# A change to a kernel

A Trainium2 kernel in raw Bass. Each change is traced through the code before it is run; then its result is given, and at the end why.

## The inputs

From the reference program:

~~~python
D_MODEL = 2048
BATCH = 1
SEQ = 256
DEPTH = 2
N_MIXERS = 2
HEAD_DIM = 128
N_QK_HEADS = D_MODEL // HEAD_DIM
N_V_HEADS = 2 * N_QK_HEADS
QK_DIM = N_QK_HEADS * HEAD_DIM
V_DIM = N_V_HEADS * HEAD_DIM
GDN_CONV_DIM = 2 * QK_DIM + V_DIM
GDN_PROJ_DIM = GDN_CONV_DIM + V_DIM + 4 * N_V_HEADS
SHORT_CONV_WIDTH = 5
CHUNK = 64
CONF_WIDTH = 31
FFN_HIDDEN = (8 * D_MODEL + 3 * 256 - 1) // (3 * 256) * 256
N_GDN_LAYERS = (DEPTH + 1) // 2
N_CONF_LAYERS = DEPTH // 2
RMS_EPS = 1e-6
LN_EPS = 1e-5
L2_EPS = 1e-6
kernel_name = "hybrid_gdn_conformer_encoder"
_drawn_inputs = setup_inputs
def setup_inputs(seed: int = 0) -> dict:
    key = jax.random.key(seed)
    ks = iter(jax.random.split(key, 32))
    f32 = jnp.float32
    nrm = lambda shape, s: jax.random.normal(next(ks), shape, f32) * s
    D = D_MODEL
    dt = jnp.exp(jax.random.uniform(next(ks), (N_GDN_LAYERS, 2, N_V_HEADS), f32,
                                    float(np.log(1e-3)), float(np.log(1e-1))))
    return {
        "x": nrm((BATCH, SEQ, D), 1.0),
        "c": nrm((BATCH, D), 1.0),
        "ada_w": nrm((DEPTH, D, 6 * D), 0.5 * D ** -0.5),
        "ada_b": nrm((DEPTH, 6 * D), 0.02),
        "norm_w": 1.0 + nrm((DEPTH, 4, D), 0.1),
        "gdn_in_w": nrm((N_GDN_LAYERS, D, GDN_PROJ_DIM), D ** -0.5),
        "gdn_conv_w": nrm((N_GDN_LAYERS, SHORT_CONV_WIDTH, GDN_CONV_DIM), SHORT_CONV_WIDTH ** -0.5),
        "gdn_A_log": jnp.log(jax.random.uniform(next(ks), (N_GDN_LAYERS, 2, N_V_HEADS), f32, 1.0, 16.0)),
        "gdn_dt_bias": dt + jnp.log(-jnp.expm1(-dt)),
        "gdn_norm_w": 1.0 + nrm((N_GDN_LAYERS, HEAD_DIM), 0.1),
        "gdn_out_w": nrm((N_GDN_LAYERS, V_DIM, D), V_DIM ** -0.5),
        "cf_pw1_w": nrm((N_CONF_LAYERS, D, 2 * D), D ** -0.5),
        "cf_pw1_b": nrm((N_CONF_LAYERS, 2 * D), 0.02),
        "cf_dw_w": nrm((N_CONF_LAYERS, CONF_WIDTH, D), CONF_WIDTH ** -0.5),
        "cf_dw_b": nrm((N_CONF_LAYERS, D), 0.02),
        "cf_ln_w": 1.0 + nrm((N_CONF_LAYERS, D), 0.1),
        "cf_ln_b": nrm((N_CONF_LAYERS, D), 0.02),
        "cf_pw2_w": nrm((N_CONF_LAYERS, D, D), D ** -0.5),
        "cf_pw2_b": nrm((N_CONF_LAYERS, D), 0.02),
        "ffn_in_w": nrm((DEPTH, D, 2 * FFN_HIDDEN), D ** -0.5),
        "ffn_out_w": nrm((DEPTH, FFN_HIDDEN, D), FFN_HIDDEN ** -0.5),
    }
def setup_inputs(seed=0):
    import zlib
    import numpy as np
    out = dict(_drawn_inputs(seed))
    spreads = {}
    factors = {'cf_pw1_b': 5.313, 'cf_dw_b': 3.037, 'cf_ln_b': 5.366, 'cf_pw2_b': 3.136}
    for name, (base, spread) in spreads.items():
        noise = np.random.default_rng([zlib.crc32(name.encode()), seed]).standard_normal(out[name].shape)
        drawn = base * np.exp(spread * noise) if base else spread * noise
        out[name] = __import__('jax').numpy.asarray(drawn.astype(out[name].dtype))
    for name, factor in factors.items():
        out[name] = (out[name] * factor).astype(out[name].dtype)
    return out
~~~

## The kernel

This version passes the check below. Parts that the changes do not touch are left out, as marked.

~~~python
import concourse.bass as bass
from concourse import mybir
from contextlib import ExitStack, contextmanager
P = 128
D = 2048
T = 256
TT = T // P
KC = D // P
NSL = 512
KT = 4
TILE = KT * NSL
HQ, HV = 16, 32
QKV = 2 * HQ * P + HV * P
NQKV = QKV // NSL
VD = HV * P
NZ = VD // NSL
TAPS = 5
CTAPS = 31
# ... lines 19 to 25 stand in the diff
    def __init__(self, sem, n=0):
        self.sem, self.n, self.off = sem, n, 0
    def inc(self, instruction):
        instruction.then_inc(self.sem, 1)
        self.n += 1
    def at(self):
        return self.n + self.off
    def wait(self, engine):
        engine.wait_ge(self.sem, self.at())
    @contextmanager
    def loop(self, engine, start, end, per):
        n0 = self.n
        with engine.Fori(start, end) as i:
            self.off = (i - start) * per
            yield i
        assert self.n == n0 + per
        self.n, self.off = n0 + per * (end - start), 0
def build(nc, x_in, c_in, ada_w, ada_b, norm_w, gdn_in_w, gdn_conv_w, gdn_A_log, gdn_dt_bias,
# ... lines 44 to 48 left out
    AX = mybir.AxisListType.X
    ds = bass.ds
    MUL, ADD, SUB, MIN = ALU.mult, ALU.add, ALU.subtract, ALU.min
    I32 = mybir.dt.int32
    G_QKV = 0
    G_Z = G_QKV + 4 * NQKV
    G_GO = G_Z + 4 * NZ
# ... lines 56 to 60 left out
    S_Z = S_QKV + NQKV
    S_GO = S_Z + NZ
    S_F0 = S_GO + 4
# ... lines 64 to 67 left out
    with stack:
        def sb(name, shape, dt=F32, at=stack):
            return at.enter_context(nc.sbuf_tensor(name, shape, dt))
        def sem(name):
            return stack.enter_context(nc.semaphore(name))
# ... lines 73 to 86 left out
        core_keys = sb("core_keys", [P, 4, 3, P], at=core_st)
        core_queries = sb("core_queries", [P, 4, 3, P], at=core_st)
        core_st.close()
        whi = sb("whi", [P, 2, TILE], F32R)
# ... lines 91 to 96 stand in the diff
        cond = sb("cond", [P, KC])
        mod = sb("mod", [P, 12, KC])
        aff = sb("aff", [P, 4, KC])
        cwc = sb("cwc", [P, 4, KC])
        st = sb("st", [P, 8, TT])
        spart = sb("spart", [P, TT, 4])
# ... lines 103 to 192 left out
        yg = sb("yg", [P, TT, D], at=p2)
        dump0 = sb("dump0", [P, NSL], at=p2)
        sb("apart2", [P, 512], at=p2)
        cwb0 = sb("cwb0", [P, D], at=p2)
        aring2 = sb("aring2", [P, 2, D], at=p2)
        aacc2 = sb("aacc2", [P, D], at=p2)
# ... lines 199 to 201 left out
        aacc3 = sb("aacc3", [P, 2, D], at=p3)
# ... lines 203 to 207 left out
        hf3 = sb("hf3", [P, 2, 4, T], at=p3)
# ... lines 209 to 227 left out
        psg = stack.enter_context(nc.psum_tensor("psg", [P, 2, TT, NSL], F32))
        pst = stack.enter_context(nc.psum_tensor("pst", [P, 4, T], F32))
        psn = stack.enter_context(nc.psum_tensor("psn", [P, 4, T], F32))
# ... lines 231 to 240 left out
        w_used = sem("w_used")
        ps_read = sem("ps_read")
        a_land = [sem(f"a_land{i}") for i in range(2)]
        a0_land = [sem(f"a0_land{i}") for i in range(4)]
        a_used = sem("a_used")
        a_fin = sem("a_fin")
        mod_ok = sem("mod_ok")
# ... lines 248 to 260 left out
        xn_ok = sem("xn_ok")
        pre_tr = sem("pre_tr")
        hf_v, hf_s = sem("hf_v"), sem("hf_s")
# ... lines 264 to 267 left out
        yq_ok = sem("yq_ok")
        yr_ok = sem("yr_ok")
        yrt_ok = sem("yrt_ok")
        yc_ok = sem("yc_ok")
# ... lines 272 to 297 left out
        c_p = sem("c_p")
        rows_out, rr_out = sem("rows_out"), sem("rr_out")
        s_land = sem("s_land")
        inv_out0, inv_out = sem("inv_out0"), sem("inv_out")
# ... lines 302 to 307 stand in the diff
        d0_done, d1_done = sem("d0_done"), sem("d1_done")
        la_done = sem("la_done")
        aq_done = sem("aq_done")
        w_done, wt_done, t_done, t64_done = (sem(n) for n in ("w_done", "wt_done", "t_done", "t64_done"))
# ... lines 312 to 340 left out
        def invert(count, js):
            work = sinv[:, :]
            for j in js:
# ... lines 344 to 347 left out
                count.wait(nc.vector)
                count.inc(nc.vector.tensor_tensor(tmp, sdec[:, :, m:32, j].unsqueeze(3).broadcast_to(shape),
                                                  work[:, :, j, 0:m].unsqueeze(2).broadcast_to(shape), MUL))
                count.wait(nc.vector)
# ... lines 352 to 366 left out
        def _(sp):
            def load_w(g, slot, src, dst=None, unsplit=0, raw=False):
                if raw:
                    sp.wait_ge(w_used, g - 3)
                elif not isinstance(g, int) or g >= 4:
                    sp.wait_ge(w_lo, g - 3 - unsplit)
                sp.dma_start(tile4(wraw[:, slot, :]) if dst is None else dst, src).then_inc(w_land[slot], 16)
            def load_ada(a, ring, flat, k):
# ... lines 375 to 377 left out
                if not isinstance(a, int) or a >= 2:
                    sp.wait_ge(a_used, a - 1)
# ... lines 380 to 536 left out
            def load_ffn(layer, g0):
# ... lines 538 to 547 left out
                with sp.Fori(0, (GRP - 1) // 2) as i:
                    at = 0
                    for s in range(2):
                        n = 2 * i + s + 1
                        for j in range(12):
                            if j < 4:
                                src = rows4(w_in, j * KT * P, n * NSL)
                            elif j < 8:
                                src = rows4(w_out, (n - 1) * NSL, (j - 4) * NSL)
                            else:
                                src = rows4(w_in, (j - 8) * KT * P, HID + n * NSL)
# ... lines 559 to 561 left out
                            if layer == 0 and j in ADA_AT:
                                flat, k = ((1, i), at) if at < 16 else ((0, 5), 6 + 2 * i + at - 16)
# ... lines 564 to 587 left out
        def _(pe):
            mm = nc.tensor.matmul
            def tr(dst, src):
                return nc.tensor.transpose(dst, src, ident[:, :])
            unsplit = [0]
            def tile32(g, slot, ps, a, kcs, first, last, ready):
# ... lines 594 to 599 left out
                i.then_inc(w_used, 1)
            def tile(g, slot, ps, a_hi, a_lo, kcs, first, last, width=NSL, ready=None):
# ... lines 602 to 604 left out
                for j, kc in enumerate(kcs):
                    wh = whi[:, slot, j * width:(j + 1) * width]
                    for n, a in enumerate((a_hi, a_lo)):
                        for t in range(TT):
                            mm(ps[:, t, 0:width], a[:, kc, t * P:(t + 1) * P], wh,
                               start=first and j + n == 0, stop=False)
                pe.wait_ge(w_lo, g + 1 - unsplit[0])
                for j, kc in enumerate(kcs):
                    wl = wlo[:, slot, j * width:(j + 1) * width]
                    for t in range(TT):
                        i = mm(ps[:, t, 0:width], a_hi[:, kc, t * P:(t + 1) * P], wl, start=False,
# ... lines 616 to 636 stand in the diff
            pe.wait_ge(init, 4)
            pe.wait_ge(vec_land, 16 * 14)
            pe.wait_ge(sq_ok, 2)
            vps = psg[:, :, :, :].rearrange("p a b n -> p (a b n)")
            for n in range(12):
                if n != 3:
                    i = tr(vps[:, n * P:(n + 1) * P], stage[:, n, :])
            i.then_inc(vec_tr, 1)
            pe.wait_ge(xn_ok, TT)
            pe.wait_ge(cond_ok, 1)
            for q in range(4):
                if q >= 2:
                    pe.wait_ge(xt_ok, q - 1)
                for j in range(4):
                    for t in range(TT):
                        i = tr((pst, psn)[q % 2][:, j, t * P:(t + 1) * P], y1[:, t, (4 * q + j) * P:(4 * q + j + 1) * P])
                i.then_inc(pre_tr, 1)
            pe.wait_ge(xt_ok, 4)
            fin(KC, aacc[:, 0, :])
            pe.wait_ge(mod_ok, 1)
            pe.wait_ge(a_used, 2 * KC - 1)
# ... lines 658 to 660 left out
            i.then_inc(a_fin, 1)
# ... lines 662 to 664 left out
            i.then_inc(a_used, 1)
            def gate_cols():
                pe.wait_ge(wba_land, 16)
                pe.wait_ge(mod_ok, 2)
                for kc in range(KC):
                    if kc % 4 == 0:
                        pe.wait_ge((hf_v, hf_s)[kc // 4 % 2], kc // 8 + 1)
# ... lines 672 to 678 left out
            def qkv_slice(s, par, lag1, lag2, after={}):
                S = S_QKV + s
                for j in range(4):
                    if j == 0 and (not isinstance(S, int) or S >= 2):
                        pe.wait_ge(ps_read, S - 1)
# ... lines 684 to 689 left out
            def lags(s, par, j, lag1, lag2):
                if j == 0 and lag1:
                    pe.wait_ge(ps_read, S_QKV + s)
# ... lines 693 to 773 left out
            def step(s):
# ... lines 775 to 810 left out
                if A:
# ... lines 812 to 816 left out
                    for v in range(2):
                        for t in range(TT):
                            for d in range(2):
                                _, g = halves(d, 64 * d)
# ... lines 821 to 830 left out
                if M:
                    if s == 0:
                        pe.wait_ge(ps_read, S_GO)
# ... lines 834 to 887 left out
            def go_tile(j):
                if j == 0:
                    pe.wait_ge(aq_done, HQ)
                tile32(G_GO + j, (G_GO + j) % 4, psg[:, S_GO % 2], oT, range(4 * j, 4 * j + 4), j == 0, j == 7, (oT_done, 2 * j + 2))
# ... lines 892 to 894 left out
                go_tile(j)
            unsplit[0] = 8
            for n in range(1, 4):
                pe.wait_ge(ps_read, S_GO + n - 1)
# ... lines 899 to 906 stand in the diff
                    for j, kcs in enumerate(kcs_tiles):
                        tile(g + j, (g0 + par[1] + j) % 2, psg[:, (s0 + par[0]) % 2], a_hi, a_lo, kcs, j == 0,
                             j == len(kcs_tiles) - 1, ready=ready and ready(j))
                        if after:
# ... lines 911 to 914 left out
                def turn(n):
                    pe.wait_ge(ps_read, s0 + 6 * n + 2)
                    pe.wait_ge(g_lo_ok, GRP * f + n)
                    for b in range(4):
                        for t in range(TT):
                            i = tr(pst[:, b, t * P:(t + 1) * P], gg[:, t, b * P:(b + 1) * P])
                    i.then_inc(g_tr, 1)
                def outs(n, S, par, g, gpar):
                    for j in range(4):
                        sl(S + j, (par + j, gpar + j), g + j, [range(4)], g_hi, g_lo,
                           ready=lambda _: (g_lo_ok, GRP * f + n + 1))
                with pe.Fori(0, (GRP - 1) // 2) as i:
                    for s in range(2):
                        n = 2 * i + s + 1
                        S, g = s0 + 2 + 12 * i + 6 * s, g0 + 8 + 24 * i + 12 * s
                        sl(S, (0, 0), g, whole, h_hi3, h_lo3, after=lambda j: turn(n - 1) if j == 0 else None)
                        outs(n - 1, S + 1, 1, g + 4, 0)
# ... lines 932 to 938 stand in the diff
                fin(176 + 16 * f, aacc3[:, 0, :])
                outs(GRP - 1, s0 + 2 + 6 * (GRP - 1), 0, g0 + 8 + 12 * (GRP - 1), 0)
            pre(1, y)
            ffn(0, G_F0, S_F0, 1)
            pre(2, y)
            def turn2(ready, src, dst, done, free):
# ... lines 945 to 947 left out
                for b in range(4):
                    for t in range(TT):
                        i = tr(dst[:, b, t * P:(t + 1) * P], src[:, t, b * P:(b + 1) * P])
                i.then_inc(done, 1)
            def pw1_pair(n, lag):
                for j in range(8):
                    if j % 4 == 0:
                        pe.wait_ge(ps_read, S_P1 + 2 * n + j // 4 - 1)
# ... lines 956 to 992 left out
            with pe.Fori(0, 2) as i:
                for s in range(2):
                    n = 2 * i + s
                    pe.wait_ge(ps_read, S_P2 + n - 1)
# ... lines 997 to 1002 left out
        def _(dve):
            tt, ts, stt = nc.vector.tensor_tensor, nc.vector.tensor_scalar, nc.vector.scalar_tensor_tensor
            unsplit = [0]
            def lo(g, j):
                dve.wait_ge(w_hi, g + 1 - unsplit[0])
                tt(wlo[:, j % 2, :], wraw[:, j % 4, :], whi[:, j % 2, :].bitcast(F32), SUB).then_inc(w_lo, 1)
            def ada(a, par, ring, acc, k, first=False):
                dve.wait_ge(a_land[par], 8 * (a - 2 * KC - par) + 16)
                c = cond[:, ds(k, 1)]
                if first:
                    ts(acc, ring[:, par, :], c, None, MUL).then_inc(a_used, 1)
                else:
                    dve.wait_ge(a_used, a)
                    stt(acc, ring[:, par, :], c, acc, MUL, ADD).then_inc(a_used, 1)
            def mod_add(n, flat):
# ... lines 1018 to 1023 stand in the diff
                    ADD, MUL).then_inc(aff_ok, 1)
                for t in range(TT):
                    r = st[:, 2 * n, t:t + 1]
# ... lines 1027 to 1029 left out
                    ts(xn[:, t, :], x[:, t, :], r, None, MUL).then_inc(xn_ok, 1)
                dve.wait_ge(aff_ok, n + 1)
                if hi is None:
                    for q in (0, 2):
                        dve.wait_ge(pre_tr, 4 * n + q + 1)
                        for j in range(4):
                            kc = 4 * q + j
                            i = ts(hfb[:, kc, :], pst[:, j, :], aff[:, n, kc:kc + 1], mod[:, 3 * n, kc:kc + 1], MUL, ADD)
                        i.then_inc(hf_v, 1)
                    return
                def low(q):
                    dve.wait_ge((hf_v, hf_s)[q % 2], 2 * n + q // 2 + 1)
                    dve.wait_ge(pre_hi, (0, 4, 8, 8)[n] + q + 1)
                    tt(lo_[:, 4 * q:4 * q + 4, :], hfb[:, q % 2], hi[:, 4 * q:4 * q + 4, :].bitcast(F32),
                       SUB).then_inc(pre_lo, 1)
                for q in (0, 2):
                    dve.wait_ge(pre_tr, 4 * n + q + 1)
                    if q:
                        dve.wait_ge(pre_lo, low0 + 1)
                    for j in range(4):
# ... lines 1050 to 1058 stand in the diff
                dve.wait_ge(yq_ok, 8 * n + 2 * j + 2)
                yj = yb[:, :, j * NSL:(j + 1) * NSL]
                tt(yj, yj, cw[:, j * NSL:(j + 1) * NSL].unsqueeze(1).broadcast_to([P, TT, NSL]), MUL).then_inc(yc_ok, 1)
            def post(n, yb, cw):
# ... lines 1063 to 1073 stand in the diff
                dve.wait_ge(mod_ok, mods)
                stt(cwc[:, n, :], mod[:, 3 * n + 2, :], 1.0,
                    vec[:, NV_NORM + (2 * n + 1) * KC:NV_NORM + (2 * n + 2) * KC], ADD, MUL).then_inc(cwc_ok, 1)
            dve.wait_ge(cond_ok, 1)
            for n in range(2):
                for k in range(KC):
                    a = KC * n + k
                    if a == 2 * KC - 1:
# ... lines 1082 to 1087 left out
                    if k == 0:
                        ts(aacc[:, n, :], aring0[:, a % 4, :], cond[:, k:k + 1], None, MUL).then_inc(a_used, 1)
                    else:
                        dve.wait_ge(a_used, a)
                        stt(aacc[:, n, :], aring0[:, a % 4, :], cond[:, k:k + 1], aacc[:, n, :], MUL, ADD).then_inc(a_used, 1)
            dve.wait_ge(vec_ok, 1)
            mod_add(1, 0)
            dve.wait_ge(a_fin, 2)
            tt(vec[:, NV_C:NV_C + KC], psn[:, 0, 0:KC], vec[:, NV_ADAB + KC:NV_ADAB + 2 * KC], ADD).then_inc(half_ok, 1)
            dve.wait_ge(half_ok, 1)
            dve.wait_ge(a_used, 2 * KC)
            tt(mod[:, 1, :], psn[:, 2, 0:KC], vec[:, NV_C:NV_C + KC], ADD).then_inc(mod_ok, 1)
            dve.wait_ge(mod_ok, 2)
            stt(aff[:, 0, :], mod[:, 1, :], 1.0, vec[:, NV_NORM:NV_NORM + KC], ADD, MUL).then_inc(aff_ok, 1)
            dve.wait_ge(aff_ok, 1)
            def scaled(q):
# ... lines 1104 to 1106 left out
                i.then_inc(hf_v, 1)
            def low(q):
                dve.wait_ge((hf_v, hf_s)[q % 2], q // 2 + 1)
                dve.wait_ge(pre_hi, q + 1)
                tt(h_lo[:, 4 * q:4 * q + 4, :], xT[:, 4 * q:4 * q + 4, :], h_hi[:, 4 * q:4 * q + 4, :].bitcast(F32),
                   SUB).then_inc(pre_lo, 1)
# ... lines 1113 to 1121 left out
            flat = "p a b -> p (a b)"
# ... lines 1123 to 1126 left out
            def gate_a():
# ... lines 1128 to 1132 left out
                pr.wait(dve)
                pr.inc(ts(bt[:, 0, :, 64:128], bt[:, 0, :, 64:128], -1.0, None, MUL))
            def gate_t():
                dve.wait_ge(ba_done, 1)
                nc.vector.tensor_copy(baT, psn[:, 0, :]).then_inc(ba_T, 1)
            def gate_b():
                dve.wait_ge(c_s, 4)
                pr.wait(dve)
                pr.inc(stt(bt[:, 2].rearrange(flat), bt[:, 0].rearrange(flat), 0.0, bt[:, 1].rearrange(flat), MIN, SUB))
                pr.wait(dve)
# ... lines 1143 to 1184 left out
            def conv(s, par, blocks):
# ... lines 1186 to 1189 left out
                for n, k in enumerate((2, 0, 1, 3, 4)):
# ... lines 1191 to 1194 left out
                    for blk in blocks:
                        w = vec[:, ds(NV_CONV + k * (QKV // P) + 4 * s + blk, 1)]
                        src, dst = pst[:, blk, a + off:b + off], cv[:, par, blk, a:b]
# ... lines 1198 to 1283 left out
            def decayed(h, kind, done):
# ... lines 1285 to 1293 left out
                i.then_inc(done, 1)
# ... lines 1295 to 1354 left out
            for q in range(8):
                dve.wait_ge(osp_hi, q + 1)
                tt(o_lo[:, 4 * q:4 * q + 4, :], oT[:, 4 * q:4 * q + 4, :], o_hi[:, 4 * q:4 * q + 4, :].bitcast(F32),
                   SUB).then_inc(osp_lo, 1)
            unsplit[0] = 8
            def ada2(m):
                ada(64 + m, m % 2, aring2, aacc2[:, :], m, first=m == 0)
# ... lines 1362 to 1369 stand in the diff
                        ada2(m)
                    if j == 6:
                        if n == 1:
                            dve.wait_ge(cw_land, 16)
# ... lines 1374 to 1379 stand in the diff
                nm = GRP * f
                def mul(n, S, g_end):
                    dve.wait_ge(w_used, g_end)
                    dve.wait_ge(ps_read, S)
                    if f or not isinstance(n, int):
                        dve.wait_ge(g_tr, nm + n)
                    tt(gg[:, :, :], psg[:, (s0 + 1) % 2], sg[:, :, :], MUL).then_inc(ps_read, 1)
                def g_low(n):
                    dve.wait_ge(g_hi_ok, nm + n + 1)
                    tt(g_lo[:, :, :], pst[:, :, :], g_hi[:, :, :].bitcast(F32), SUB).then_inc(g_lo_ok, 1)
                def y_sum(S, g_end, par, j, n):
                    dve.wait_ge(w_used, g_end)
                    yj = y[:, :, j * NSL:(j + 1) * NSL]
                    dve.wait_ge(ps_read, S)
                    tt(yj, psg[:, (s0 + par) % 2], yj, ADD).then_inc(ps_read, 1)
                for j in range(8):
                    if j >= 2:
                        lo(g0 + j, g0 + j)
                    if j < 6:
                        ada((80, 176)[f] + j, j % 2, aring3, aacc3[:, 0, :], j, first=j == 0)
                dve.wait_ge(y_zero, f + 1)
                with dve.Fori(0, (GRP - 1) // 2) as i:
                    at = 0
                    for s in range(2):
                        n = 2 * i + s + 1
                        S, g = s0 + 2 + 12 * i + 6 * s, g0 + 8 + 24 * i + 12 * s
                        for j in range(12):
                            if 6 <= j < 10:
                                y_sum(S + j - 5, g + j - 1, j - 5, j - 6, n - 1)
                            lo(g + j, g0 + j)
                            if j == 0:
# ... lines 1411 to 1416 stand in the diff
                                if at < 16:
                                    ada(86 + 18 * i + at, at % 2, aring3, aacc3[:, 1, :], at, first=at == 0)
                                else:
# ... lines 1420 to 1426 stand in the diff
                lo(gl + 1, g0 + 1)
                g_low(GRP - 1)
                mod_add(11 + f, 5 + 6 * f)
                cw_col(1 + 2 * f, 11 + f)
                for j in range(4):
# ... lines 1432 to 1434 left out
                    if j == 2:
                        dve.wait_ge(cw_land, 16 * (2 * f + 2))
                        for n in range(3):
                            post_col(2 * f + 1, n, y, cwb)
            ffn(0, G_F0, S_F0)
# ... lines 1440 to 1453 left out
            def dw(n, part):
                for m, k in part:
                    off = k - CTAPS // 2
                    a, e = max(0, -off), T - max(0, off)
                    for b in range(4):
# ... lines 1459 to 1461 left out
                        src = glu[:, b, a + off:e + off]
# ... lines 1463 to 1477 left out
            def dw_last(part):
                for m, k in part:
                    off = k - CTAPS // 2
                    a, e = max(0, -off), T - max(0, off)
                    for b in range(2):
# ... lines 1483 to 1485 left out
                        src, dst = glu[:, b, a + off:e + off], dwo[:, 12 + b, a:e]
# ... lines 1487 to 1536 left out
            def low(q):
                dve.wait_ge(ln_s, 5 + 2 * (q + 1))
                tt(h_lo3[:, 4 * q:4 * q + 4, :], hf3[:, q % 2], h_hi3[:, 4 * q:4 * q + 4, :].bitcast(F32),
                   SUB).then_inc(pre_lo, 1)
# ... lines 1541 to 1545 left out
            def y_bias(n, par):
                dve.wait_ge(w_used, G_P2 + 4 * n + 4)
                for t in range(TT):
                    i = tt(y[:, t, ds(n * NSL, NSL)], psg[:, (S_P2 + par) % 2, t, :], pw2b[:, ds(n * NSL, NSL)], ADD)
                i.then_inc(ps_read, 1)
# ... lines 1551 to 1568 left out
        def _(act):
            av = nc.scalar.activation
            def hi(g, j, free=True):
                act.wait_ge(w_land[j % 4], 4 * (g - j % 4) + 16)
                if free and (not isinstance(g, int) or g >= 2):
                    act.wait_ge(w_used, g - 1)
                av(whi[:, j % 2, :], wraw[:, j % 4, :], ACT.Copy).then_inc(w_hi, 1)
            dump = psg[:, :, :, :].rearrange("p a b n -> p (a b n)")
            def squares(n, ready):
                for t in range(TT):
                    act.wait_ge(*ready(t))
                    av(dump, x[:, t, :], ACT.Square, accum_out=st[:, 2 * n, t:t + 1]).then_inc(sq_ok, 1)
                    act.wait_ge(sq_ok, TT * n + t + 1)
                    av(st[:, 2 * n, t:t + 1], st[:, 2 * n, t:t + 1], ACT.Sqrt, scale=1.0 / D, bias=epsr[:, 1:2]).then_inc(rt_ok, 1)
            def out_squares(n, j, yb, dump_at, ready):
                act.wait_ge(*ready)
                for t in range(TT):
                    if 8 * n + 2 * j + t:
                        act.wait_ge(yq_ok, 8 * n + 2 * j + t)
                    if n and j + t == 0:
                        act.wait_ge(yr_ok, 2 * n)
                    av(dump_at, yb[:, t, j * NSL:(j + 1) * NSL], ACT.Square, accum_out=spart[:, t, j:j + 1]
                       ).then_inc(yq_ok, 1)
# ... lines 1592 to 1596 left out
            def pre(n, hi_, hfb, low0):
                act.wait_ge(aff_ok, n + 1)
                def odd(q):
                    act.wait_ge(pre_tr, 4 * n + q + 1)
                    if q == 3 and hi_ is not None:
                        act.wait_ge(pre_lo, low0 + 2)
                    for j in range(4):
                        kc = 4 * q + j
                        i = av(hfb[:, kc, :] if hi_ is None else hfb[:, 1, j, :], psn[:, j, :], ACT.Identity, bias=mod[:, 3 * n, kc:kc + 1],
                               scale=aff[:, n, kc:kc + 1])
                    i.then_inc(hf_s, 1)
# ... lines 1608 to 1618 stand in the diff
                high(3)
            act.wait_ge(crow_tr, 1)
            av(cond[:, :], psn[:, 3, 0:KC], ACT.Silu).then_inc(cond_ok, 1)
            act.wait_ge(init, 7)
            act.wait_ge(x_land, 16)
            for t in range(TT):
                av(dump, x[:, t, :], ACT.Square, accum_out=st[:, 0, t:t + 1]).then_inc(sq_ok, 1)
# ... lines 1626 to 1629 left out
            for n, (at, w) in enumerate(((0, 128), (128, 96), (224, 96), (320, 0), (336, 128), (464, 128), (592, 64),
                                         (656, 128), (784, 128), (912, 128), (1040, 112), (1152, 80))):
                if w:
                    i = av(vec[:, at:at + w], dump[:, n * P:n * P + w], ACT.Copy)
            i.then_inc(vec_ok, 1)
            for t in range(TT):
                act.wait_ge(rs_ok, t + 1)
                av(y1[:, t, :], x[:, t, :], ACT.Copy, scale=st[:, 0, t:t + 1]).then_inc(xn_ok, 1)
            for q in range(4):
                act.wait_ge(pre_tr, q + 1)
                av(xT[:, 4 * q:4 * q + 4, :], (pst, psn)[q % 2][:, :, :], ACT.Copy).then_inc(xt_ok, 1)
# ... lines 1641 to 1643 left out
            def scaled(q):
# ... lines 1645 to 1647 left out
                i.then_inc(hf_s, 1)
            def high(q):
                act.wait_ge((hf_v, hf_s)[q % 2], q // 2 + 1)
# ... lines 1651 to 1658 left out
            def qk_silu(s, par):
# ... lines 1660 to 1664 left out
                av(sq[:, :, :], sv[:, :, :], ACT.Square).then_inc(l2sq_done, 1)
# ... lines 1666 to 1670 left out
            def qk_log(s):
                act.wait_ge(nrm_done, s + 1)
                act.wait_ge(kn_ready, s)
                av(rn[:, :, :], psn[:, :, :], ACT.Ln, bias=epsr[:, 0:1]).then_inc(ln_done, 1)
# ... lines 1675 to 1677 left out
            def v_back(s):
                act.wait_ge(vb_done, s - 7)
                act.wait_ge(kn_out, 16 * s)
                av(kn[:, :, :], psn[:, :, :], ACT.Copy).then_inc(vb_ev, 1)
            def evac(s, par):
                act.wait_ge(w_used, G_QKV + 4 * s + 4)
                if not isinstance(s, int) or s:
                    act.wait_ge(ps_read, S_QKV + s)
# ... lines 1686 to 1715 left out
            def kk_evac(n):
# ... lines 1717 to 1719 left out
                blocks = psn[:, :, :].rearrange("p b (t m) -> p b t m", t=TT)
# ... lines 1721 to 1837 left out
            def y_evac(n):
                act.wait_ge(w_used, G_GO + 8 * n + 8)
                av(yg[:, :, n * NSL:(n + 1) * NSL], psg[:, (S_GO + n) % 2, :, :], ACT.Copy).then_inc(ps_read, 1)
            act.wait_ge(w_used, G_GO)
            for n in range(1, 4):
                for j in range(8):
                    hi(G_GO + 8 * n + j, G_GO + j, free=n > 1 or j > 1)
                    if j == 1:
                        y_evac(n - 1)
                    if j == 4:
# ... lines 1848 to 1855 stand in the diff
            pre(1, h_hi3, hf3, 4)
            def ffn(f, g0, s0):
                nm = GRP * f
                def gate(S, par, g_end):
                    act.wait_ge(w_used, g_end)
                    act.wait_ge(ps_read, S)
                    av(sg[:, :, :], psg[:, (s0 + par) % 2], ACT.Silu).then_inc(ps_read, 1)
                def g_high(n):
                    act.wait_ge(g_tr, nm + n + 1)
                    av(g_hi[:, :, :], pst[:, :, :], ACT.Copy).then_inc(g_hi_ok, 1)
# ... lines 1866 to 1902 left out
            def half(n, which):
                act.wait_ge(w_used, G_P1 + 8 * n + 4 * which + 4)
                act.wait_ge(ps_read, S_P1 + 2 * n + which)
                act.wait_ge((t_a, t_g)[which], n)
                av(ev4[:, which, :, :], psg[:, (S_P1 + which) % 2], ACT.Copy).then_inc(ps_read, 1)
# ... lines 1908 to 1928 left out
            def square(q):
                av(lnsq[:, q, :], dwo[:, 4 * q:4 * q + 4, :].rearrange("p k t -> p (k t)"), ACT.Square).then_inc(ln_s, 1)
# ... lines 1931 to 1941 left out
            for q in range(4):
# ... lines 1943 to 1951 left out
                av(h_hi3[:, 4 * q:4 * q + 4, :], hf3[:, q % 2], ACT.Copy).then_inc(ln_s, 1)
# ... lines 1953 to 1960 left out
            out_squares(2, 3, y, sg4[:, 0:2, :].rearrange("p a t -> p (a t)"), (ps_read, S_F1))
# ... lines 1962 to 1964 left out
            pre(3, h_hi3, hf3, 12)
            ffn(1, G_F1, S_F1)
        @block.gpsimd
        def _(pool):
            ms, sel = nc.gpsimd.memset, nc.gpsimd.affine_select
            ms(ident[:, :], 0.0).then_inc(init, 1)
            pool.wait_ge(init, 1)
            sel(out=ident[:, :], in_=ident[:, :], compare_op=ALU.not_equal, fill=1.0, base=0,
                pattern=[[-1, P]], channel_multiplier=1).then_inc(init, 1)
            ms(stage[:, :, :], 0.0).then_inc(init, 1)
# ... lines 1975 to 1980 stand in the diff
            pr.wait(pool)
            for n, (sign, op) in enumerate(((1, ALU.is_ge), (-1, ALU.is_gt), (-1, ALU.is_ge), (1, ALU.is_gt))):
                pr.inc(sel(out=tri[:, n, :], in_=tri[:, n, :], compare_op=op, fill=0.0, base=0,
                           pattern=[[sign, P]], channel_multiplier=-sign))
# ... lines 1985 to 1991 left out
            with pool.Fori(0, 8) as s:
# ... lines 1993 to 1996 left out
                pool.dma_start(d_qkn[ds(4 * s, 4)].rearrange("b p t -> p b t"), kn[:, :, :]).then_inc(kn_out, 16)
# ... lines 1998 to 2001 left out
            def store_z(z, par):
                pool.wait_ge(ps_read, S_Z + z + 1)
# ... lines 2004 to 2009 left out
                pool.dma_start(d_z[:, :, ds(z * NSL, NSL)].rearrange("t p n -> p t n"), zw[:, :, :]).then_inc(z_out, 16)
            pool.wait_ge(kn_out, 16 * 8)
            def load_kst(n):
                pool.dma_start(kst[:, :, :], d_qkn[ds(HQ + 4 * n, 4)].rearrange("b p t -> p b t")).then_inc(kst_land, 16)
# ... lines 2014 to 2028 left out
            pool.wait_ge(a_used, 64)
            pr.inc(ms(sinv[:, :], 0.0))
            pr.wait(pool)
# ... lines 2032 to 2038 left out
            pool.wait_ge(a_fin, 4)
            pr.inc(ms(tri0[:, :, :], 0.0))
            pr.wait(pool)
            for d in range(2):
                sign = 1 - 2 * d
                pr.inc(sel(out=tri0[:, d, :], in_=tri0[:, d, :], compare_op=ALU.is_ge, fill=-1000.0, base=0,
                           pattern=[[sign, P]], channel_multiplier=-sign))
# ... lines 2046 to 2048 left out
            pool.wait_ge(w_lo, G_GO - 1)
            pr.inc(ms(inv_a[:, :, :, :], 0.0))
            pool.wait_ge(w_lo, G_GO)
# ... lines 2052 to 2055 left out
            def cw(n, dst, ready):
# ... lines 2057 to 2102 left out
~~~

## The check

Each version is built for the chip and then run in the instruction-level simulator with its race detector on. The run must end, and the outputs must be finite and agree with the reference within bounds. A version can fail by a data race, a semaphore race, a deadlock, NaN or inf, wrong values, a read of memory that it has not written, or a refusal by the build. The simulator fills memory that was never written with NaN and refuses most reads of bytes that still belong to an earlier tile. The race detector takes semaphore waits and drains, with what follows from them, as order. Queue order serves between TensorE's matmuls and transposes, except in the row-tile case below; on another engine it does not order a compute instruction's write after an earlier compute instruction's read, whatever the distance. It also counts as data races, when nothing orders them, two engines on one PSUM bank and 32-partition quadrant, reads included; two matmuls from different row tiles of one tiling mode into one bank and quadrant; and two Pool instructions in which different Q7 cores both read or both write the same 16 partitions, the cores being counted from each operand's start partition. A wait on an engine's compute instruction covers its earlier compute instructions. Most reads of SBUF or PSUM bytes last written under another tensor's name are refused, padding included.

## Change 1, to the kernel above

~~~diff
--- before.py
+++ after.py
@@ -19,7 +19,7 @@
 TAPS_V = (CTAPS // 2,) + tuple(k for k in range(CTAPS) if k != CTAPS // 2)
 HID = 5632
 GRP = HID // NSL
-ADA_AT = (0, 1, 2, 3, 4, 5, 8, 10, 11)
+ADA_AT = (0, 1, 2, 3, 4, 5, 7, 10, 11)
 NBLK = T // 32
 RMS_EPS, LN_EPS, L2_EPS = 1e-6, 1e-5, 1e-6
 class Tally:
@@ -91,6 +91,8 @@
         wlo = sb("wlo", [P, 2, TILE], F32R)
         ident = sb("ident", [P, P])
         ones = sb("ones", [P, P])
+        fold = sb("fold", [P, P])
+        parts = sb("parts", [P, 64])
         NV_NORM, NV_ADAB, NV_C, NV_CONV, NV_DW, NV_CF = 0, 128, 320, 336, 656, 1152
         vec = sb("vec", [P, 1232])
         V_PW1B, V_DWB, V_LNW, V_LNB = NV_CF, NV_CF + 32, NV_CF + 48, NV_CF + 64
@@ -302,6 +304,7 @@
         qk_land, v_land, z_land = (sem(n) for n in ("qk_land", "v_land", "z_land"))
         rr_land = [sem(f"rr_land{i}") for i in range(2)]
         om_done = sem("om_done")
+        fold_ok, part_done = sem("fold_ok"), sem("part_done")
         inv_land = [sem(f"inv_land{i}") for i in range(3)]
         kq_done = sem("kq_done")
         ex_done = sem("ex_done")
@@ -616,21 +619,30 @@
                                stop=last and j == len(kcs) - 1)
                 i.then_inc(w_used, 1)
             def pre(n, src):
-                for q in range(4):
-                    if q == 0:
-                        pe.wait_ge(xn_ok, TT * (n + 1))
-                    if q >= 2:
-                        pe.wait_ge((hf_v, hf_s)[q % 2], 2 * n + 1)
-                    ps = (pst, psn)[q % 2]
+                for _ in range(16):
+                    mm(pst[:, 0:2, :].rearrange("p a t -> p (a t)"), ident[:, :], vec[:, 0:NSL], start=True, stop=True)
+                for t in range(TT):
+                    pe.wait_ge(xn_ok, TT * n + t + 1)
+                    for q in range(2):
+                        for j in range(4):
+                            i = tr((pst, psn)[q][:, j, t * P:(t + 1) * P], src[:, t, (4 * q + j) * P:(4 * q + j + 1) * P])
+                        if t == TT - 1:
+                            i.then_inc(pre_tr, 1)
+                for q in range(2, 4):
+                    pe.wait_ge((hf_v, hf_s)[q % 2], 2 * n + 1)
                     for j in range(4):
                         for t in range(TT):
-                            i = tr(ps[:, j, t * P:(t + 1) * P], src[:, t, (4 * q + j) * P:(4 * q + j + 1) * P])
+                            i = tr((pst, psn)[q % 2][:, j, t * P:(t + 1) * P], src[:, t, (4 * q + j) * P:(4 * q + j + 1) * P])
                     i.then_inc(pre_tr, 1)
             def fin(a_end, acc):
                 pe.wait_ge(a_used, a_end)
                 for kc in range(KC):
                     i = mm(psn[:, 0, kc:kc + 1], acc[:, kc * P:(kc + 1) * P], ones[:, 0:1], start=True, stop=True)
                 i.then_inc(a_fin, 1)
+            def fold_parts(done):
+                pe.wait_ge(fold_ok, 8)
+                pe.wait_ge(part_done, done)
+                mm(psn[:, 0, 0:64], fold[:, :], parts[:, :], start=True, stop=True).then_inc(a_fin, 1)
             pe.wait_ge(init, 2)
             pe.wait_ge(crow_land, 16)
             nc.tensor.transpose(psn[:, 3, 0:KC], crow, ident[0:KC, 0:KC]).then_inc(crow_tr, 1)
@@ -899,8 +911,8 @@
                 for j in range(8):
                     tile(G_GO + 8 * n + j, (G_GO + j) % 2, psg[:, (S_GO + n) % 2], o_hi, o_lo,
                          range(4 * j, 4 * j + 4), j == 0, j == 7, ready=(osp_lo, j + 1))
-                    if (n, j) == (3, 3):
-                        fin(80, aacc2)
+                    if (n, j) == (3, 4):
+                        fold_parts(2)
             def ffn(f, g0, s0, n_pre):
                 def sl(S, par, g, kcs_tiles, a_hi, a_lo, ready=None, after=None):
                     pe.wait_ge(ps_read, S - 1)
@@ -932,7 +944,7 @@
                         def last(j):
                             if f == 0 and s == 1 and j == 2:
                                 pe.wait_ge(mod_ok, 5 + i)
-                                fin(102 + 18 * i, aacc3[:, 1, :])
+                                fold_parts(2 * i + 4)
                         sl(S + 5, (1, 0), g + 8, whole, h_hi3, h_lo3, after=last)
                 turn(GRP - 1)
                 pe.wait_ge(mod_ok, 10 + f)
@@ -1018,6 +1030,19 @@
                 dve.wait_ge(a_fin, n)
                 tt(mod[:, ds(flat, 1), :].rearrange("p a k -> p (a k)"), psn[:, 0, 0:KC],
                    vec[:, ds(NV_ADAB + flat * KC, KC)], ADD).then_inc(mod_ok, 1)
+            def turn_parts(a_end, acc, blocks):
+                dve.wait_ge(a_used, a_end)
+                nc.vector.transpose(blocks, acc).then_inc(part_done, 1)
+            def sum_parts(blocks, done):
+                dve.wait_ge(part_done, done)
+                nc.vector.tensor_reduce(parts[:, :], blocks.rearrange("p (b i) -> p b i", i=32), axis=AX, op=ADD).then_inc(part_done, 1)
+            def mod_fold(n, flat):
+                dve.wait_ge(a_fin, n)
+                for a in range(4):
+                    r = slice(32 * a, 32 * a + 32)
+                    i = tt(mod[r, ds(flat, 1), :].rearrange("p a k -> p (a k)"), psn[r, 0, a:64:4],
+                           vec[r, ds(NV_ADAB + flat * KC, KC)], ADD)
+                i.then_inc(mod_ok, 1)
             def pre(n, xn, hi, lo_, hfb, mods, low0, weights=None):
                 dve.wait_ge(mod_ok, mods)
                 stt(aff[:, n, :], mod[:, 3 * n + 1, :], 1.0, vec[:, NV_NORM + 2 * n * KC:NV_NORM + (2 * n + 1) * KC],
@@ -1050,9 +1075,11 @@
                         kc = 4 * q + j
                         i = ts(hfb[:, 0, j, :], pst[:, j, :], aff[:, n, kc:kc + 1], mod[:, 3 * n, kc:kc + 1], MUL, ADD)
                     i.then_inc(hf_v, 1)
-                    if q == 0 and weights:
-                        weights()
-                    low(q // 2)
+                    if q == 0:
+                        low(0)
+                        if weights:
+                            weights()
+                        low(1)
                 low(2)
                 low(3)
             def post_col(n, j, yb, cw):
@@ -1063,11 +1090,12 @@
                 r = st[:, 2 * n + 1, :]
                 dve.wait_ge(yq_ok, 8 * (n + 1))
                 nc.vector.tensor_reduce(r, spart[:, :, :], axis=AX, op=ADD).then_inc(yr_ok, 1)
-                post_col(n, 3, yb, cw)
+                if n:
+                    post_col(n, 3, yb, cw)
                 dve.wait_ge(yrt_ok, n + 1)
                 nc.vector.reciprocal(r, r).then_inc(yr_ok, 1)
                 dve.wait_ge(yr_ok, 2 * n + 2)
-                dve.wait_ge(yc_ok, 4 * (n + 1))
+                dve.wait_ge(*((yc_ok, 4 * n + 3) if n else (ps_read, S_F0)))
                 for t in range(TT):
                     stt(x[:, t, :], yb[:, t, :], st[:, 2 * n + 1, t:t + 1], x[:, t, :], MUL, ADD).then_inc(x_up, 1)
             def cw_col(n, mods):
@@ -1362,8 +1390,12 @@
             for n in range(1, 4):
                 for j in range(8):
                     lo(G_GO + 8 * n + j, G_GO + j)
-                    if (n, j) == (3, 4):
-                        mod_add(5, 4)
+                    if (n, j) == (3, 2):
+                        turn_parts(80, aacc2[:, :], aring2[:, 0, :])
+                    if (n, j) == (3, 3):
+                        sum_parts(aring2[:, 0, :], 1)
+                    if (n, j) == (3, 5):
+                        mod_fold(5, 4)
                     for m in GO_ADA[n, j]:
                         if m == 0:
                             dve.wait_ge(w_used, G_GO + 8)
@@ -1374,6 +1406,9 @@
                         post_col(0, n - 1, yg, cwb0)
             lo(G_F0, G_F0)
             dve.wait_ge(x_land, 32)
+            dve.wait_ge(w_used, G_GO + 32)
+            tt(yg[:, :, 3 * NSL:4 * NSL], psg[:, (S_GO + 3) % 2], cwb0[:, 3 * NSL:4 * NSL].unsqueeze(1).broadcast_to([P, TT, NSL]), MUL
+               ).then_inc(ps_read, 1)
             post(0, yg, cwb0)
             pre(1, y, h_hi3, h_lo3, hf3, 5, 4, lambda: lo(G_F0 + 1, G_F0 + 1))
             def ffn(f, g0, s0):
@@ -1411,6 +1446,10 @@
                                 mul(n - 1, S - 1, g)
                             if j == 2:
                                 g_low(n - 1)
+                            if f == 0 and s == 1 and j == 8:
+                                turn_parts(102 + 18 * i, aacc3[:, 1, :], hf3[:, :, :, :].rearrange("p a b t -> p (a b t)"))
+                            if f == 0 and s == 1 and j == 9:
+                                sum_parts(hf3[:, :, :, :].rearrange("p a b t -> p (a b t)"), 2 * i + 3)
                             if f and j == 6:
                                 ada(182 + 2 * i + s, s, aring3, aacc3[:, 0, :], 6 + 2 * i + s)
                             if f == 0 and j in ADA_AT:
@@ -1420,7 +1459,7 @@
                                     ada(86 + 18 * i + at, at % 2, aring3, aacc3[:, 0, :], 6 + 2 * i + at - 16)
                                 at += 1
                     if f == 0:
-                        mod_add(6 + i, 6 + i)
+                        mod_fold(6 + i, 6 + i)
                 gl, Sl = g0 + 8 + 12 * (GRP - 1), s0 + 2 + 6 * (GRP - 1)
                 lo(gl, g0)
                 mul(GRP - 1, Sl - 1, gl)
@@ -1608,11 +1647,12 @@
                 def high(q):
                     act.wait_ge((hf_v, hf_s)[q % 2], 2 * n + q // 2 + 1)
                     av(hi_[:, 4 * q:4 * q + 4, :], hfb[:, q % 2], ACT.Copy).then_inc(pre_hi, 1)
-                odd(1)
                 if hi_ is None:
+                    odd(1)
                     odd(3)
                     return
                 high(0)
+                odd(1)
                 high(1)
                 high(2)
                 odd(3)
@@ -1848,8 +1888,10 @@
                         out_squares(0, n - 1, yg, dump0[:, :], (ps_read, S_GO + n))
             hi(G_F0, G_F0)
             root_table()
-            y_evac(3)
-            out_squares(0, 3, yg, dump0[:, :], (ps_read, S_F0))
+            act.wait_ge(w_used, G_GO + 32)
+            for t in range(TT):
+                act.wait_ge(yq_ok, 6 + t)
+                av(dump0[:, :], psg[:, (S_GO + 3) % 2, t, :], ACT.Square, accum_out=spart[:, t, 3:4]).then_inc(yq_ok, 1)
             out_root(0)
             hi(G_F0 + 1, G_F0 + 1)
             squares(1, lambda t: (x_up, t + 1))
@@ -1975,6 +2017,12 @@
             ms(ones[:, :], 1.0).then_inc(init, 1)
             for n, e in enumerate((L2_EPS, RMS_EPS, 1.0)):
                 ms(epsr[:, n:n + 1], e).then_inc(init, 1)
+            fr = Tally(fold_ok)
+            fr.inc(ms(fold[:, :], 0.0))
+            for k in range(-3, 4):
+                fr.wait(pool)
+                fr.inc(sel(out=fold[:, :], in_=fold[:, :], compare_op=ALU.not_equal, fill=1.0, base=32 * k,
+                           pattern=[[-1, P]], channel_multiplier=1))
             pr = Tally(c_init)
             pool.wait_ge(pre_lo, 4)
             pr.inc(ms(tri[:, :, :], 1.0))
~~~

### Trace

1. The hunks in order.
- `ADA_AT`: slot 8 becomes 7; still nine ada loads per half trip.
- New SBUF `fold` [128,128] and `parts` [128,64]; semaphores `fold_ok`, `part_done`.
- PE `pre`: 16 dummy matmuls into `pst[:, 0:2]` reading `vec[:, 0:512]`; transposes per t; `pre_tr` still 4 per call.
- PE `fold_parts`: `fold.T @ parts` into `psn[:, 0, 0:64]`, increments `a_fin`; replaces `fin(80)` and `fin(102+18i)`.
- DVE `turn_parts`, `sum_parts`, `mod_fold` replace `mod_add(5,4)` and `mod_add(6+i,6+i)`; scratch is `aring2[:,0]` and `hf3`.
- DVE `pre`: `low(0)` moves before `weights()`.
- DVE `post`: for n=0 no `post_col(0,3)`; waits change.
- DVE: new `tt` reads `psg[:, (S_GO+3)%2]`, writes `yg` column 3, increments `ps_read`.
- ACT `pre`: `high(0)` before `odd(1)`.
- ACT: `y_evac(3)` and `out_squares(0,3)` replaced by Squares reading `psg[:, (S_GO+3)%2, t]`.
- Pool builds `fold`, 8 increments of `fold_ok`.

2. Fold arithmetic. DVE transposes 32×32 blocks, so `blocks[32a+r, 32b+i] = acc[32a+i, 32b+r]`. The reduce over i gives `parts[32a+r, b]`, a quadrant's sum for column 32b+r. The selects fill 1.0 where p − col + 32k = 0 for k = −3..3, so `fold[p,m]` = 1 when p ≡ m mod 32. Then `psn[m,0,b]` is the full sum of column 32b + m%32. `mod[32a+r, kc]` needs column 128kc+32a+r, so b = 4kc+a, which is `a:64:4`, 16 elements. The indices agree.

3. Fold semaphores. `fold_ok`: memset 1, seven selects each behind `fr.wait`, total 8, matching `pe.wait_ge(fold_ok, 8)`. `part_done`: GO turn 1, sum waits 1 and gives 2, PE waits 2. FFN trip i=0: turn 3, sum waits 3, gives 4, PE waits 4. i=4: 11, 12, PE waits 12. Consistent. `parts` is rewritten in trip i after `mod_fold` of the trip before waited on `a_fin`, so the earlier PE read is covered. `mod_fold` has one SBUF tensor input, one PSUM input, each slice starting at 32a; legal.

4. `a_used` with the new `ADA_AT`. In s=1, at runs 9..14 at j=0..5 and 15 at j=7, which makes `a_used` 102+18i. `turn_parts` at j=8 waits for exactly that, issued earlier on the same queue. No cycle: PE's `fold_parts` follows tile g+10, DVE's sum at j=9 needs only `w_hi` for g+9. In GO, `turn_parts(80)` at (3,2) needs ada m=15 issued before it; `GO_ADA` is left out and is not judged.

5. Scratch reuse. `aring2[:,0]` was last read by ada m=14, covered by `a_used >= 80`. `hf3` is read by ACT `high(3)` and DVE `low(3)` before the FFN; DVE `low(3)` waited `pre_hi`, and later `w_used` waits imply PE used `h_lo3`. The next `pre(2)` writes follow `part_done` 12 through PE's wait and `pre_tr`. Closed.

6. `yc_ok` and `ps_read` counts. n=0 now gives 3 increments; n=1 gives 4, total 7 = 4·1+3; n=2 gives 11. The `ps_read` increment of `y_evac(3)` passes to the DVE `tt`, bringing it to S_GO+4 = S_F0, which `post(0)` waits on. Are columns 0..2 still covered without `yc_ok`? A wait on the later `tt` covers DVE's earlier `post_col` writes, so yes. Is the increment ordered after `y_evac(2)`'s? DVE's `post_col(0,2)` waited `yq_ok` 6, which followed `ps_read >= S_GO+3` on ACT. One order only.

7. The last GO slice in PSUM. `psg` is [128, 2, 2, 512] fp32: each (par, t) is 2 KiB, one bank. DVE: `dve.wait_ge(w_used, G_GO + 32)`, then `tt(yg[...], psg[:, (S_GO + 3) % 2], ...)` reads both banks, all four quadrants. ACT: `act.wait_ge(w_used, G_GO + 32)`, `act.wait_ge(yq_ok, 6 + t)`, then `av(dump0, psg[:, (S_GO + 3) % 2, t, :], ACT.Square, ...)` reads bank t on all quadrants. Before the change ACT alone read these banks and the Squares read `yg` in SBUF.

8. Is the ACT read ordered after the DVE read? The `tt` signals only `ps_read` (to S_F0). The removed `out_squares` call carried `(ps_read, S_F0)`; the new loop has no `ps_read` wait. ACT's waits are `w_used` (PE), `yq_ok` 6 and 7 (ACT's own increments), and those of `hi(G_F0)`: `w_land` and `w_used >= G_F0-1`, none after the `tt`. PE's tiles up to G_GO+31 precede the `tt`. `root_table` is left out and is unchanged, and the DVE increment did not exist before.

9. Is the DVE read ordered after the ACT read? DVE's waits before the `tt` are `lo(G_F0)` on `w_hi`, from `hi(G_F0)`, which ACT issues before the Squares; `x_land` 32, a DMA; and `w_used`. `yq_ok >= 8` is waited only inside `post(0)`, after the `tt`. Neither direction is ordered. The Trainium skill, "PSUM — Partial Sum Buffer", states that two engines on one bank and quadrant collide even when both only read, and the check counts that pair as a data race. It is unordered on every schedule: both wait for the same `w_used` value, and neither waits for the other.

10. A follow-on. PE reuses parity (S_GO+3)%2 at slice S_F0+1 after `ps_read >= S_F0`, now DVE's signal only. But `pre(1)` precedes it, and `xn_ok` follows `yq_ok` 8 through `post(0)`, so the PE write is covered.

11. Dummy matmuls in `pre`. They write `pst` bank 0 with no wait of their own. For `pre(2)`, the last `pst` readers are `g_high` and `g_low(GRP-1)`; PE's final `outs` waits `g_lo_ok`, which follows both. For `pre(1)` and `pre(3)` the last `pst` readers sit in left-out lines, so this stays open. `vec[:, 320:336]` is written by DVE at `half_ok`, before `mod_ok` 2, which PE waited on; all of 0:512 is written.

12. Reordered `pre`. t=0 transposes wait `xn_ok` 2n+1 and read only `src[:,0]`. `pre_tr` 4n+1 rides on the last q=0 transpose at t=1, 4n+2 on q=1. DVE reads `pst` while PE writes `psn`, different banks. DVE `low(0)` waits `pre_hi` from `high(0)`, which waits `hf_v` just given; `low(1)` waits `hf_s` from `odd(1)`; q=2 waits `pre_lo >= low0+1`, met by `low(0)`. No cycle.

13. Weighing. Steps 2 to 6, 10 and 12 close. Step 11 and `GO_ADA` rest on unseen lines. Steps 7 to 9 show ACT and DVE reading the same two `psg` banks with no semaphore between them, certain on every schedule, met at the end of the GO projection. The forecast is a PSUM bank data race.

Verdict before the run: it fails with a data race (chance of passing: 3 in 100).

### Result

The version failed with a data race.

~~~text
PsumBankConflict: PSUM bank conflict (core 0): Activation READ(psg) and the earlier DVE READ(psg) both use PSUM bank 2, partitions 0-31, and nothing orders them: the earlier instruction is DVE instruction #1141 and engine Activation is only synchronized with DVE instructions through #1139.
Prior Instruction I-11160 : DVE TensorTensor wait:S[w_used]>=128 out=[dt.float32@yg_set+1536:[[4096, 128], [2048, 2], [1, 512]]] in=[dt.float32@psg_set+1024:[[2048, 128], [1, 1024]], dt.float32@cwb0_set+1536:[[2048, 128], [0, 2], [1, 512]]] op=AluOpType.mult  update:S[ps_read]++1
Current Instruction I-15318 : ACT Activation wait:S[yq_ok]>=6 out=[dt.float32@dump0_set:[[512, 128], [1, 512]], dt.float32@spart_set+3:[[8, 128], [1, 1]]] in=[dt.float32@psg_set+1024:[[2048, 128], [1, 512]], 0, 1, 0] func=ActivationFunctionType.Square  update:S[yq_ok]++1
~~~

## Trying a fix

Steps 7 to 9 found it: the DVE `tt` on `psg` (instruction #1141, wait `w_used`>=128) and ACT's Square (wait `yq_ok`>=6) both read bank 2, with ACT synchronised only through DVE #1139. A repair must order them; DVE waiting `yq_ok` 8 makes `ps_read` S_F0 cover both readers.

~~~diff
--- before.py
+++ after.py
@@ -1408,4 +1408,5 @@
             dve.wait_ge(x_land, 32)
             dve.wait_ge(w_used, G_GO + 32)
+            dve.wait_ge(yq_ok, 8)
             tt(yg[:, :, 3 * NSL:4 * NSL], psg[:, (S_GO + 3) % 2], cwb0[:, 3 * NSL:4 * NSL].unsqueeze(1).broadcast_to([P, TT, NSL]), MUL
                ).then_inc(ps_read, 1)
~~~

The first three slices give `yq_ok` 6 and the two new Squares give 8, so both banks are read by ACT before DVE reads them. The Squares wait for nothing that DVE does after this point, and `post(0)` already waits for 8, so no cycle arises. No count changes. Left open are the left-out readers of `pst` before the dummy matmuls, and the scratch `aring2` against loads into tensors that may share its bytes. Chance of passing: 80 in 100.

The patched version passed the check.

The run confirms that ordering DVE's `tt` after ACT's Squares clears the message; the patched version was not run on a chip. It cures the fault and keeps the direct PSUM reads. It gives up the overlap of DVE on bank 2 with ACT on bank 3: `yq_ok` 7 would free bank 2, but the `tt` reads both banks in one instruction and would have to be split to use that. The wait could also stand on ACT, as `ps_read` at S_F0 before the Squares; no run shown tries either. No run tested the other hunks alone.

## Why change 1 failed

The rule that decides it comes from the Trainium skill, "PSUM — Partial Sum Buffer": two engines must not share a bank and quadrant unordered, reads included. Before the change ACT's `y_evac(3)` alone read these banks, and the last Squares read `yg` in SBUF.

A chip would be harmed when the reads overlap: that page reports `PSUM_COLLISION` (status 1004) and wrong read data for ScalarE and VectorE reads; not run on a chip here.

The trace in hindsight. Steps 7 to 9 decided it, and they hold.

Step 4 is false in "DVE's sum at j=9 needs only `w_hi` for g+9". At j=9 `y_sum` runs first and waits `w_used >= g+8` and `ps_read >= S+4`, and `sum_parts` waits `part_done >= 2i+3`. All are met before `fold_parts` behind tile g+10, so no cycle forms.

Step 5 also misnames the next writer of `hf3`. `pre_hi` stands at 8 for both n=2 and n=3 in `(0, 4, 8, 8)[n]`, so `pre(2)` is the call with `hi is None`, which writes `hfb[:, kc, :]` for 16 values of kc and not the [P, 2, 4, T] `hf3`. Inside the FFN loop the next writer is `turn_parts` of the next trip, which follows the `a_fin` wait in `mod_fold`, and so the `sum_parts` that read `hf3`. After the loop the `hf3` writers come after `pre(2)`, so the step's conclusion is not harmed.

Step 4 (`GO_ADA`), step 8 (`root_table`) and step 11 (the `pst` readers before `pre(1)` and `pre(3)`) rested on left-out lines. The message places ACT's knowledge of DVE short of the `tt`, which settles step 8. The patched version keeps `turn_parts(80)` and the dummy matmuls and passed, so the checker accepts both.

To carry over. When a PSUM evacuation done by one engine is split so that ScalarE and VectorE both read the matmul result, list the banks and quadrants each reads and, where both read the same one, look for a chain of waits from one reader to the other, directly or through a third engine. A common wait on the matmul's semaphore orders neither reader after the other.
